# A change to a kernel

A Trainium2 kernel in Tile. Each change is traced through the code before it is run; then its result is given, and at the end why.

## The inputs

From the reference program:

~~~python
D_MODEL = 1024
BATCH = 1
SEQ = 256
DEPTH = 2
GRID_W = 64
CTX_LEN = 256
Q_BLOCK = 128
ROPE_BASE = 10000.0
EPS = 1e-6
DIFF_HEADS = 4
DIFF_HEAD_DIM = 64
DIFF_V_DIM = 2 * DIFF_HEAD_DIM
HYENA_WIDTH = 256
HYENA_ORDER = 2
HYENA_SHORT = 3
FILT_EMB = 33
FILT_HIDDEN = 64
DECAY_TARGET = 1e-2
FAST_DECAY = 0.3
SLOW_DECAY = 1.5
CONF_WIDTH = 256
CONF_KERNEL = 31
MLA_HEADS = 4
MLA_Q_RANK = 256
MLA_KV_RANK = 128
MLA_NOPE = 64
MLA_ROPE = 32
MLA_V = 64
MLA_SCALE = (MLA_NOPE + MLA_ROPE) ** -0.5
N_BRANCH = 4
N_EXPERTS = 16
EC_CAPACITY = 2
EXPERT_HIDDEN = 1024
DIFF_QK_W = DIFF_HEADS * 2 * DIFF_HEAD_DIM
DIFF_V_W = DIFF_HEADS * DIFF_V_DIM
HYENA_PROJ = (HYENA_ORDER + 1) * HYENA_WIDTH
CONF_PROJ = 2 * CONF_WIDTH
GATE_PROJ = N_BRANCH * D_MODEL
IN_SPLITS = (DIFF_QK_W, DIFF_QK_W, DIFF_V_W, HYENA_PROJ, CONF_PROJ, MLA_Q_RANK, MLA_KV_RANK, MLA_ROPE, GATE_PROJ)
BRANCH_WIDTHS = (DIFF_V_W, HYENA_WIDTH, CONF_WIDTH, MLA_HEADS * MLA_V)
~~~

The reference program's inputs, by name, type and shape:

~~~text
x: float32 [1, 256, 1024]
c: float32 [1, 1024]
ctx: float32 [1, 256, 1024]
c_ctx: float32 [1024]
ada_w: float32 [2, 1024, 6144]
ada_b: float32 [2, 6144]
norm_mix_g: float32 [2, 1024]
norm_ffn_g: float32 [2, 1024]
w_in: float32 [2, 1024, 7328]
diff_lambda: float32 [2, 4, 64]
diff_subln_g: float32 [2, 128]
hyena_short_w: float32 [2, 3, 768]
hyena_short_b: float32 [2, 768]
filt_w1: float32 [2, 33, 64]
filt_b1: float32 [2, 64]
filt_freq: float32 [2, 2, 64]
filt_w2: float32 [2, 64, 64]
filt_b2: float32 [2, 64]
filt_w3: float32 [2, 64, 1024]
hyena_skip: float32 [2, 2, 256]
conf_dw_w: float32 [2, 31, 256]
conf_ln_g: float32 [2, 256]
conf_ln_b: float32 [2, 256]
mla_q_norm_g: float32 [2, 256]
mla_kv_norm_g: float32 [2, 128]
mla_w_uq: float32 [2, 256, 384]
mla_w_ukv: float32 [2, 128, 512]
w_branch: float32 [2, 1280, 1024]
w_out: float32 [2, 1024, 1024]
w_router: float32 [2, 1024, 16]
w_exp_in: float32 [2, 16, 1024, 2048]
w_exp_out: float32 [2, 16, 1024, 1024]
final_norm_g: float32 [1024]
~~~

## The kernel

This version passes the check below. Parts that the changes do not touch are left out, as marked.

~~~python
import math
from contextlib import ExitStack
import numpy as np
import concourse.bass as bass
import concourse.tile as tile
from concourse import mybir
from concourse._compat import with_exitstack
F32 = mybir.dt.float32
F32R = mybir.dt.float32r
U32 = mybir.dt.uint32
AF = mybir.ActivationFunctionType
OP = mybir.AluOpType
AX = mybir.AxisListType
D = 1024
KC = 8
SEQ = 256
NT = 512
DEPTH = 2
GRID_W = 64
# ... lines 20 to 23 left out
CAP = 32
TAPS = 31
TWO_PI_HI = 6.28125
TWO_PI_MID = float(np.floor((2 * math.pi - TWO_PI_HI) * 2.0 ** 20) / 2.0 ** 20)
TWO_PI_LO = float(np.float32(2 * math.pi - TWO_PI_HI - TWO_PI_MID))
ROUND = 1.5 * 2.0 ** 23
_COLS = [("g_mix", 8), ("g_ffn", 8), ("short_w", 18), ("short_b", 6), ("conf_w", 2 * TAPS), ("ln_g", 2), ("ln_b", 2),
         ("qn_g", 2), ("kvn_g", 1), ("subln", 1), ("fb1", 1), ("fb2", 1), ("fr1", 1), ("fr2", 1), ("router", 128)]
_COFF, _n = {}, 0
for _k, _w in _COLS:
    _COFF[_k] = (_n, _w)
    _n += _w
NCL = _n
NCOL = DEPTH * NCL + 16
# ... lines 38 to 44 stand in the diff
        o[k] = (n, w)
        n += w
    return o, n
_OA, NTA = _offsets(_TA)
_OB, NTB = _offsets(_TB)
_OC, NTC = _offsets(_TC)
_OD, NTD = _offsets(_TD)
def _rope(rot):
    f = np.float32
    rows = SEQ // GRID_W
    row = np.repeat(np.arange(rows), GRID_W).astype(f)
    col = np.tile(np.arange(GRID_W), rows).astype(f)
    nf = rot // 4
    inv = (f(10000.0) ** (-np.arange(nf, dtype=f) / f(nf))).astype(f)
    ang = np.concatenate([row[:, None] * inv, col[:, None] * inv], axis=-1).astype(f)
    return np.cos(ang).astype(f).T, np.sin(ang).astype(f).T
def _tables():
# ... lines 62 to 71 left out
    cs, sn = _rope(64)
    b["cosd"] = np.tile(cs, (4, 1))
# ... lines 74 to 80 left out
    cs, sn = _rope(32)
    cm, sm = np.ones((128, 256)), np.zeros((128, 256))
    cm[64:80], cm[80:96] = cs, cs
# ... lines 84 to 86 left out
    for i in range(16):
        rm[80 + i, 64 + i] = -1.0
        rm[64 + i, 80 + i] = 1.0
    b["rm"] = rm
    n, n2 = SEQ, 2 * SEQ
    t = np.arange(n)
    f = np.arange(n)
    def chunks(m):
        return m.reshape(2, 128, n).transpose(1, 0, 2).reshape(128, 2 * n)
    ang = 2 * math.pi * ((t[:, None] * f[None, :]) % n2) / n2
# ... lines 97 to 107 stand in the diff
    c["ci"], c["si"] = chunks(ci), chunks(si)
# ... lines 109 to 115 stand in the diff
    z = np.concatenate([tl, np.cos(fr * w), -np.sin(fr * w)], axis=-1).astype(g)
    zt = np.zeros((128, 256))
    zt[:33] = z.T
    d["zt"] = zt
    out = []
    for tab, src in ((_TA, a), (_TB, b), (_TC, c), (_TD, d)):
        out.append(np.concatenate([np.asarray(src[k], np.float32) for k, _ in tab], axis=1))
    return out
_DBG = None
class Ev:
    def __init__(self, t=None):
        self.t = t
class Order:
# ... lines 129 to 131 left out
    def load(self, mb):
        self.dma = max(self.dma, self.t["pe"]) + mb * 2.95
        return self.dma + 2.0
    def run(self, gens):
        live = [[g, 0.0, None, None] for g in gens]
        while live:
            best = None
            for th in live:
                if th[2] is not None:
                    if th[2].t is None:
# ... lines 142 to 146 left out
                if best is None or th[1] < best[1]:
                    best = th
            assert best is not None, [th[0].__name__ for th in live]
# ... lines 150 to 166 left out
def _a(n):
    return 0.19 + n / 1200
def _d(n):
    return 0.07 + n / 960
def _q(n):
    return 0.1 + n / 480
@with_exitstack
def kernel_body(ctx: ExitStack, tc: tile.TileContext, x, ctxt, cols, skip, lamb, fng, ta, tb, tcn, td,
                       fw1, fw2, fw3, ada_w, ada_b, w_in, w_uq, w_ukv, w_branch, w_out, w_ei, w_eo, out):
    nc = tc.nc
    PS = bass.MemoryType.PSUM
    const = ctx.enter_context(tc.tile_pool(name="const", bufs=1))
# ... lines 179 to 187 left out
    def psc():
        return ps("psc", 3)
# ... lines 190 to 200 left out
    def tokens(t):
        return (ctxt if t < 2 else x)[(t % 2) * 128:(t % 2 + 1) * 128, :]
    tat = const.tile([128, NTA], F32, name="tat")
    nc.sync.dma_start(tat, ta)
    def dump(name, ap):
        if _DBG is not None:
            d = nc.dram_tensor("dbg_" + name, list(ap.shape), F32, kind="ExternalOutput").ap()
            _DBG.append("dbg_" + name)
            nc.sync.dma_start(d, ap.bitcast(F32) if ap.dtype == F32R else ap)
    def T(o, t, key):
        a, w = o[key]
# ... lines 212 to 215 left out
    ones = const.tile([128, 128], F32, name="ones")
    nc.vector.memset(ones, 1.0)
    mhalf = const.tile([128, 8], F32, name="mhalf")
    nc.vector.memset(mhalf, -0.5)
    def col(l, key):
        a, w = _COFF[key]
        return colt[:, l * NCL + a:l * NCL + a + w]
    def rsqrt(dst, src, scale):
        n = src.shape[-1]
        t = sm(n, "rsq")
        nc.vector.tensor_scalar(t, src, scale, EPS, op0=OP.mult, op1=OP.add)
        nc.gpsimd.tensor_tensor(dst, t, mhalf[:, :n], op=OP.pow)
# ... lines 228 to 233 left out
    nc.vector.scalar_tensor_tensor(cthv, cthv, 1.0, craw, op0=OP.add, op1=OP.mult)
# ... lines 235 to 244 left out
    nc.vector.tensor_reduce(lsv, lpv, axis=AX.X, op=OP.add)
    nc.scalar.activation(ls, ls, AF.Exp)
    nc.vector.tensor_tensor(lamt, lsv[:, :, 1], lsv[:, :, 0], op=OP.subtract)
    lam_init = [0.8 - 0.6 * math.exp(-0.3 * l) for l in range(DEPTH)]
    for l in range(DEPTH):
        nc.vector.tensor_scalar(lamt[:, l:l + 1], lamt[:, l:l + 1], -lam_init[l], None, op0=OP.add)
    S = Order()
    NT2 = 37
    def normed(t, dst, hrow):
        s2, ss = sm(2, "ss2"), sm(1, "ss")
        for n in range(2):
            nc.scalar.activation(psc(), hrow[:, n * 512:(n + 1) * 512], AF.Square, accum_out=s2[:, n:n + 1])
        nc.vector.tensor_tensor(ss, s2[:, 0:1], s2[:, 1:2], op=OP.add)
        r = sm(1, "rs")
        rsqrt(r, ss, 1.0 / D)
        nc.vector.tensor_scalar(dst, hrow, r, None, op0=OP.mult)
# ... lines 261 to 267 left out
    for l in range(DEPTH):
# ... lines 269 to 272 left out
        TQ = NT - q0
# ... lines 274 to 279 left out
        with ExitStack() as dctx:
# ... lines 281 to 283 left out
            dp = dctx.enter_context(tc.tile_pool(name=f"dense{l}", bufs=1))
            acc = dp.tile([128, KC, TQ], F32, name="acc")
            dctx.enter_context(tc.manual_schedule())
            def t2(name, dt=F32, w=512):
                return dp.tile([128, w], dt, name=name, tag="t2", bufs=NT2)
            def load2(src, name, w=512, parts=128):
                t = t2(name, w=w)
                nc.sync.dma_start(t[:parts], src)
                return t
            def split(hi, lo, src):
                nc.scalar.copy(hi, src)
                nc.vector.tensor_tensor(lo, src, hi.bitcast(F32), op=OP.subtract)
# ... lines 296 to 301 left out
            def modulation(lm, g, ahead, step, after=None):
                m = mods[lm]
                final = lm == DEPTH - 1
                if after is not None:
                    yield after
                ws = []
                def load(k):
                    for j in range(4):
                        c0 = g * 2048 + j * 512
                        ws.append(load2(ada_w[lm, k * 128:(k + 1) * 128, c0:c0 + 512], "aw"))
                    arr.append(S.load(1.0))
                arr = []
                for k in range(ahead):
                    load(k)
# ... lines 316 to 320 left out
                for k0 in range(0, KC, step):
                    yield arr[k0 + step - 1]
                    p = pt()
                    for k in range(k0, k0 + step):
                        for j in range(4):
                            nc.tensor.matmul(p[32 * j:32 * j + 32, :], scol[:, k, :], ws[4 * k + j], start=k == k0,
                                             stop=k == k0 + step - 1, tile_position=(0, 32 * j))
                    nc.vector.tensor_tensor(mg, p, mg if k0 else brow, op=OP.add)
                    e = yield {"pe": 1.0 * step, "dve": _d(512)}
                    for k in range(k0 + ahead, min(k0 + ahead + step, KC)):
                        load(k)
# ... lines 332 to 336 left out
                dst = m["B" if g == 0 else f"c{g}"]
                dv = dst.rearrange("p s (j q) -> p s j q", j=4)
                for s in range(2):
                    nc.vector.tensor_copy(dv[:, s].rearrange("p j q -> p q j"), pv[:, :, :, s])
                if g != 1:
                    gain, src, key = (m["A"], dst[:, :, 8:16], "g_mix") if g == 0 else (m["A2"], dst[:, :, 0:8], "g_ffn")
                    nc.vector.tensor_scalar(gain, src, 1.0, None, op0=OP.add)
                    nc.vector.tensor_tensor(gain, gain, col(lm, key)[:, None, :].to_broadcast([128, 2, KC]), op=OP.mult)
                e = yield {"pe": 0.5, "dve": 0.6}
                rows = []
                if g == 1:
                    yield df_done
                    for s in (1,) if final else (0, 1):
                        m2[s] = [t2("r2") for _ in range(2)]
                        rows += [(j, (selc, sell)[s], m2[s][j], 0.5) for j in range(2)]
                elif g == 2:
                    rows = [(2 + j, sell if final else sels, m["r5"][:, j * 512:(j + 1) * 512], 1.0) for j in range(2)]
                for j, sel, dst, scale in rows:
                    p = pt()
                    nc.tensor.matmul(p, sel[32 * j:32 * j + 32, :], mg[32 * j:32 * j + 32, :], start=True, stop=True,
                                     tile_position=(32 * j, 0))
                    nc.scalar.activation(dst, p, AF.Copy, scale=scale)
# ... lines 359 to 444 stand in the diff
                else:
                    done.t = e + 1.0
            u_ev = Ev()
            def tokens_in():
                xt = []
                for t in range(4):
                    halves = []
# ... lines 452 to 458 stand in the diff
                if l == 0:
                    yield arr
                xn = []
                for t in range(4):
                    s2, ss = sm(2, "ss2"), sm(1, "ss")
                    for n in range(2):
                        nc.scalar.activation(psc(), xt[t][n], AF.Square, accum_out=s2[:, n:n + 1])
                    nc.vector.tensor_tensor(ss, s2[:, 0:1], s2[:, 1:2], op=OP.add)
                    r = sm(1, "rs")
                    rsqrt(r, ss, 1.0 / D)
                    xs = xt[t] if l == 0 else [t2("xn") for _ in range(2)]
                    for n in range(2):
                        nc.vector.tensor_scalar(xs[n], xt[t][n], r, None, op0=OP.mult)
                    xn.append(xs)
                    e = yield {"act": 1.2, "dve": 0.2, "pool": 0.2}
                    e = yield {"dve": 0.7}
                yield e
                yield mods[l]["ev"][0]
                for k in range(KC):
                    p = pt()
                    for t in range(4):
                        nc.tensor.transpose(p[:, t * 128:(t + 1) * 128], xn[t][k // 4][:, (k % 4) * 128:(k % 4 + 1) * 128], ident)
                    u = t2("u")
                    for s in range(2):
                        nc.vector.tensor_scalar(u[:, s * 256:(s + 1) * 256], p[:, s * 256:(s + 1) * 256], modA[:, s, k:k + 1],
                                                modB[:, s, k:k + 1], op0=OP.mult, op1=OP.add)
                    nc.scalar.copy(uh[:, k, :], u)
                    (nc.vector if k % 2 else nc.gpsimd).tensor_tensor(ul[:, k, :], u, uh[:, k, :].bitcast(F32), op=OP.subtract)
                    e = yield {"pe": 0.5, "dve": 0.8, "act": 0.5, ("dve" if k % 2 else "pool"): 0.8}
                u_ev.t = e
            uu = [(uh[:, k, :], ul[:, k, :]) for k in range(KC)]
            ac = [None] * KC
            acc_ev = [Ev() for _ in range(KC)]
# ... lines 492 to 494 left out
            def stream(items):
                parts = {}
                raws, arr = {}, {}
                def load(j):
                    if j < len(items):
                        w = rt("wi")
                        src, c0 = items[j][0]
                        nc.sync.dma_start(w.rearrange("p (k c) -> p k c", k=KC),
                                          src.rearrange("(k p) c -> p k c", p=128)[:, :, c0:c0 + 256])
                        raws[j] = w.rearrange("p (k c) -> p k c", k=KC)
                        arr[j] = S.load(1.0)
                def cut(j, i):
                    hi, lo = (dp.tile([128, 1024], F32R, name=n, tag="wq", bufs=6) for n in ("wh", "wl"))
                    if items[j][1] == "t":
                        v = [x.rearrange("p (k c) -> p k c", k=KC) for x in (hi, lo)]
                        src = raws[j][:, :, i * 128:(i + 1) * 128]
                    else:
                        v = [x.rearrange("p (k c) -> p k c", k=4) for x in (hi, lo)]
                        src = raws[j][:, 4 * i:4 * i + 4, :]
                    split(v[0], v[1], src)
                    parts[j, i] = v
                CUT = {"act": _a(1024), "dve": _d(1024)}
                for j in range(RING):
                    load(j)
                yield arr[0]
# ... lines 520 to 523 left out
                for j, (src, kind, units, fn, evs) in enumerate(items):
                    nxt = [(j + 1, 0), (j + 1, 1)] if j + 1 < len(items) else []
                    if nxt and arr[j + 1] > S.t["pe"]:
                        yield arr[j + 1]
                    if kind == "t":
                        for m in range(2):
                            (wh, wl) = parts[j, m]
                            t0, tn = units
                            if fn is gate_out:
                                n = 0
                                while tg_n[0] >= TGMAX:
                                    yield S.t["pe"] + 1.0
# ... lines 536 to 549 left out
                            del parts[j, m]
                    else:
                        if fn is out_proj and j == len(items) - 4:
# ... lines 553 to 555 left out
                        lhs = ac if fn is out_proj else uu
                        p = None
                        for n, t in enumerate(units):
# ... lines 559 to 561 left out
                            tt = slice(t * 128, (t + 1) * 128)
                            if fn is out_proj:
                                tt = slice(t * 128 - q0, (t + 1) * 128 - q0)
                            mm3(pv, [(lhs[k][0][:, tt], lhs[k][1][:, tt], parts[j, k // 4][0][:, k % 4, :],
                                      parts[j, k // 4][1][:, k % 4, :]) for k in range(KC)])
# ... lines 567 to 572 left out
                        del parts[j, 0], parts[j, 1]
# ... lines 574 to 577 left out
                    load(j + RING)
            def gate_out(p, ev):
# ... lines 580 to 582 left out
                return {"act": _a(TQ)}
            def out_proj(p, evs, t):
                cc = slice(evs[1] * 256, evs[1] * 256 + 256)
                o = t2("yo", w=256)
                nc.vector.tensor_tensor(o, p, m2[t // 2][evs[1] // 2][:, (evs[1] % 2) * 256:(evs[1] % 2 + 1) * 256], op=OP.mult)
                nc.gpsimd.tensor_tensor(h[:, t, cc], h[:, t, cc], o, op=OP.add)
                return {"dve": _d(256), "pool": _q(256)}
            acc_n = [0] * KC
            def branch(i, os, k0, ready):
                nk = len(os)
                yield ready
                ws, arr = {}, {}
                def load(d2):
                    if d2 < 4:
                        ws[d2] = []
                        for k in range(0, nk, 2):
                            w = t2("wbr")
                            nc.sync.dma_start(w.rearrange("p (k c) -> p k c", k=2),
                                              w_branch[l, (k0 + k) * 128:(k0 + k + 2) * 128].rearrange("(k p) c -> p k c", p=128)
                                              [:, :, d2 * 256:(d2 + 1) * 256])
                            ws[d2].append(w)
                        arr[d2] = S.load(nk * 0.125)
                load(0)
                for d2 in range(4):
                    yield tg_ev[i, 2 * d2]
                    yield arr[d2]
                    bs = []
                    for w in ws.pop(d2):
# ... lines 611 to 613 left out
                        e = yield {"act": _a(512), "dve": _d(512)}
                    yield e
                    for m in range(2):
                        kd = d2 * 2 + m
                        yield tg_ev[i, kd]
                        if m:
                            load(d2 + 1)
# ... lines 621 to 623 left out
                        a = acc[:, kd, :]
# ... lines 625 to 627 left out
                        if acc_n[kd] == 1:
                            nc.vector.scalar_tensor_tensor(a, g, 1.0, p[:, :TQ], op0=OP.add, op1=OP.mult)
                            yield {"pe": nk * 3 * TQ * 0.00042, "dve": _d(TQ)}
                        else:
                            nc.vector.scalar_tensor_tensor(g, g, 1.0, p[:, :TQ], op0=OP.add, op1=OP.mult)
                            nc.gpsimd.tensor_tensor(a, a, g, op=OP.add)
                            e = yield {"pe": nk * 3 * TQ * 0.00042, "dve": _d(TQ), "pool": _q(TQ)}
                        if acc_n[kd] == 4:
                            ac[kd] = t2("ah", F32R, TQ), t2("al", F32R, TQ)
                            split(ac[kd][0], ac[kd][1], a)
                            acc_ev[kd].t = yield {"act": _a(TQ), "dve": _d(TQ)}
            def split_out(src):
                hi, lo = t2("oh", F32R, TQ), t2("ol", F32R, TQ)
                nc.scalar.copy(hi, src)
                nc.gpsimd.tensor_tensor(lo, src, hi.bitcast(F32), op=OP.subtract)
# ... lines 643 to 645 left out
            hy_done, k_ev = Ev(), Ev()
            o_hy, ks = [None] * 2, []
            sw, sb_ = col(l, "short_w"), col(l, "short_b")
            def short_conv(p, ev):
# ... lines 650 to 654 left out
                nc.vector.scalar_tensor_tensor(yv[:, :, 1:], zv[:, :, :255], sw[:, 3 * c:3 * c + 1], yv[:, :, 1:],
                                               op0=OP.mult, op1=OP.add)
                nc.vector.scalar_tensor_tensor(yv[:, :, :255], zv[:, :, 1:], sw[:, 3 * c + 2:3 * c + 3], yv[:, :, :255],
                                               op0=OP.mult, op1=OP.add)
                return {"act": _a(TQ), "dve": 2 * _d(TQ)}
            def hyena():
                yield hy_ev[4][0]
                ct = [load2(tcn[:, i * 512:(i + 1) * 512], "ct") for i in range(4)]
                S.load(1.0)
                cf, sf, ci, si = (c.rearrange("p (a f) -> p a f", a=2) for c in ct)
                if last:
                    for i in range(5):
                        ks.append(load2(kdram[i], "ks"))
                    k_ev.t = S.load(1.25)
                MF = 4 * 2.04 * 0.5 * F
                def to_tokens(c0, name):
                    r = []
                    for b in range(2):
                        p = pt()
                        for s in range(ns):
                            for c in range(2):
                                nc.tensor.transpose(p[:, s * 256 + c * 128:s * 256 + (c + 1) * 128],
                                                    hy_y[c0 + c][:, s * 256 + b * 128:s * 256 + (b + 1) * 128], ident)
# ... lines 678 to 692 left out
                for o in range(2):
                    yr, yi = [], []
                    for fc in range(2):
                        f0 = slice(fc * 128, (fc + 1) * 128)
                        pr, pi = psc(), psc()
# ... lines 698 to 864 left out
            def mla():
# ... lines 866 to 869 left out
                arr = S.load(1.0)
# ... lines 871 to 894 left out
                for hd in range(4):
                    p = psc()
                    nc.tensor.matmul(p[:64, :], wukv[:, hd * 128:hd * 128 + 64], kvT, start=True, stop=True)
                    nc.scalar.copy(km[hd][:64, :], p[:64, :])
                    nc.gpsimd.tensor_copy(km[hd][R3, :], krT[R3, :])
                    e = yield {"pe": 0.86, "act": _a(512), "pool": 0.8}
                mvt = [t2("mv") for _ in range(2)]
                wv_v = wukv.rearrange("p (h c) -> p h c", h=4)[:, :, 64:]
                for t in range(4):
                    p = psc()
                    nc.tensor.matmul(p[:, :256].rearrange("p (h c) -> p h c", h=4), kvT[:, t * 128:(t + 1) * 128], wv_v,
                                     start=True, stop=True)
                    nc.scalar.copy(mvt[t // 2][:, (t % 2) * 256:(t % 2 + 1) * 256], p[:, :256])
                    yield {"pe": 0.43, "act": _a(256)}
# ... lines 909 to 911 left out
                for c in range(2):
# ... lines 913 to 916 left out
                    nc.scalar.activation(o, p[:, :TQ], AF.Copy, scale=col(l, "qn_g")[:, c:c + 1])
                    cqT.append(o)
                    e = yield {"pe": 0.5 * F, "act": _a(TQ)}
                cq_n.clear()
                yield e
                qm = [t2("qm", w=TQ) for _ in range(4)]
                for hd in range(4):
                    p = psc()
                    for c in range(2):
                        nc.tensor.matmul(p[:96, :TQ], wuq[c][:, hd * 96:(hd + 1) * 96], cqT[c], start=c == 0, stop=c == 1)
                    nc.scalar.copy(qm[hd][:96, :], p[:96, :TQ])
                    e = yield {"pe": 1.72 * F, "act": _a(TQ)}
# ... lines 929 to 938 left out
                for i in range(len(units) + 1):
                    if i < len(units):
                        s, qc, nk, hd = units[i]
                        oc = slice(qc - q0, qc - q0 + 128)
# ... lines 943 to 948 left out
                    if i > 0:
                        s, qc, nk, hd = units[i - 1]
                        oc = slice(qc - q0, qc - q0 + 128)
# ... lines 952 to 965 left out
                        nc.vector.tensor_tensor(o.rearrange("p (h c) -> p h c", h=4),
                                                po[:, :256].rearrange("p (h c) -> p h c", h=4),
                                                rr_[:, :, None].to_broadcast([128, 4, 64]), op=OP.mult)
                        yield (yield {"pe": nk / 128 * 0.08, "dve": _d(256)})
# ... lines 970 to 973 left out
                        for c in range(2):
                            pv = p[:, c * 128:(c + 1) * 128]
                            hi, lo = o_ml[c]
                            nc.scalar.copy(hi[:, oc], pv)
                            nc.vector.tensor_tensor(lo[:, oc], pv, hi[:, oc].bitcast(F32), op=OP.subtract)
                        end = yield {"pe": 0.25, "act": 2 * _a(128), "dve": 2 * _d(128)}
                yield end
                ml_done.t = end
            kd, qd, vd = ([t2(n, w=w) for _ in range(4)] if False else [None] * 4 for n, w in (("kd", 512), ("qd", TQ), ("vd", 512)))
# ... lines 983 to 988 left out
            def qk_out(p, ev):
                which, i = ev[1]
                tn = NT if which == "k" else TQ
                dst = t2("qk", w=tn)
                (kd if which == "k" else qd)[i] = dst
                nc.scalar.copy(dst, p)
                return {"act": _a(tn)}
            def v_out(p, evs, t):
                if evs[1] == 0:
                    vd[t] = t2("vd")
                nc.scalar.copy(vd[t][:, evs[1] * 256:(evs[1] + 1) * 256], p)
                return {"act": _a(256)}
            def rope(which):
                evs, xs, o0 = (dk_ev, kd, 256) if which == "k" else (dq_ev, qd, 256 - q0)
                yield evs[0][0]
                if not rope_tab:
                    rope_tab.extend(load2(tb[:, _OB[k][0]:_OB[k][0] + _OB[k][1]], k, _OB[k][1]) for k in ("cosd", "sind", "rd"))
                    yield S.load(0.35)
                cosd, sind, rd = rope_tab
                for i in range(4):
                    yield evs[i][0]
                    v = xs[i][:, o0:]
                    p = psc()
# ... lines 1012 to 1015 left out
                    nc.gpsimd.tensor_tensor(v, v, t, op=OP.add)
                    rope_end[which] = yield {"pe": 0.43, "dve": _d(256), "pool": 2 * _q(256)}
# ... lines 1018 to 1020 left out
            nc.vector.tensor_scalar(gsub, col(l, "subln"), 1.0 - lam_init[l], None, op0=OP.mult)
            def diff():
# ... lines 1023 to 1030 left out
                for i in range(len(units) + 1):
                    if i < len(units):
                        s, qc, nk, hd = units[i]
                        oc = slice(qc - q0, qc - q0 + 128)
                        es = []
                        for c in range(2):
                            hs_ = slice(64 * c, 64 * c + 64)
# ... lines 1038 to 1045 left out
                        nc.vector.scalar_tensor_tensor(e0, e0, r0, e1, op0=OP.mult, op1=OP.add)
                        end = yield {"dve": 0.1 + _d(nk) * 1.6}
# ... lines 1048 to 1052 left out
                    if i > 0:
                        s, qc, nk, hd = units[i - 1]
                        oc = slice(qc - q0, qc - q0 + 128)
# ... lines 1056 to 1071 left out
                        nc.vector.tensor_reduce(ss, ov, axis=AX.X, op=OP.add)
                        r = sm(4, "rsd")
                        rsqrt(r, ss, 1.0 / 128)
                        e = yield {"pe": nk / 128 * 0.21, "act": _a(512), "dve": _d(512) + 0.1, "pool": 0.3}
                        yield e
                        nc.vector.tensor_tensor(ov, po.rearrange("p (h c) -> p h c", h=4),
                                                r[:, :, None].to_broadcast([128, 4, 128]), op=OP.mult)
                        yield (yield {"dve": _d(512)})
# ... lines 1080 to 1082 left out
                        for hh in range(4):
# ... lines 1084 to 1086 left out
                            nc.vector.scalar_tensor_tensor(lo[:, oc], pv, gsub, hi[:, oc].bitcast(F32),
                                                           op0=OP.mult, op1=OP.subtract)
                        end = yield {"pe": 0.5, "act": 4 * _a(128), "dve": 4 * _d(128)}
# ... lines 1090 to 1095 left out
            def qt(c0, fn, evs, t0, tn):
                return ((wl_, c0), "t", (t0, tn), fn, evs)
# ... lines 1098 to 1104 left out
            for b in range(2):
                items.append(qt(O_DQ + b * 256, qk_out, dq_ev[2 * b:2 * b + 2], q0, TQ))
            for b in range(2):
                items.append(((wl_, O_DV + b * 256), "n", range(4), v_out, dv_ev[b]))
            items += gates(2) + gates(3) + gates(0)
            items += [((w_out[l], n * 256), "n", tchunks, out_proj, [Ev(), n]) for n in range(4)]
            def residual():
                yield hy_done
                for t in range(4):
                    nc.sync.dma_start(h[:, t, :], tokens(t))
            gens = []
# ... lines 1116 to 1122 stand in the diff
                     branch(1, o_hy, 4, hy_done), branch(2, o_cf, 6, cf_done), branch(3, o_ml, 8, ml_done),
                     branch(0, o_df, 0, df_done)]
            def later():
                yield from modulation(l, 2, 1, 1, hy_done)
                if not last:
                    yield from modulation(l + 1, 0, 1, 1)
# ... lines 1129 to 1135 stand in the diff
            mp = mctx.enter_context(tc.tile_pool(name=f"moe{l}", bufs=1))
            nrow = ns * NE
            xn = mp.tile([128, 4, D], F32, name="xn2")
            for t in tchunks:
                normed(t, xn[:, t, :], h[:, t, :])
            hot = mp.tile([128, 2, ns, NE * CAP], F32, name="hot")
            ic = mp.tile([128, 2, ns * 4], F32, name="ic")
            with tc.tile_pool(name=f"route{l}", bufs=1) as rp:
                u2 = rp.tile([128, KC, TQ], F32, name="u2")
                for k in range(KC):
# ... lines 1146 to 1148 left out
                    for i, s in enumerate(streams):
                        nc.vector.tensor_scalar(u2[:, k, i * 256:(i + 1) * 256], p[:, i * 256:(i + 1) * 256], modA2[:, s, k:k + 1],
                                                modc1[:, s, 8 + k:9 + k], op0=OP.mult, op1=OP.add)
                rw = col(l, "router").rearrange("p (k e) -> p k e", e=NE)
                pl = psc()
# ... lines 1154 to 1161 left out
                nc.vector.tensor_reduce(mx, plv, axis=AX.X, op=OP.max)
                aff = rp.tile([128, nlt * NE], F32, name="aff")
                affv = aff.rearrange("p (o e) -> p o e", e=NE)
                nc.vector.tensor_tensor(affv, plv, mx[:, :, None].to_broadcast([128, nlt, NE]), op=OP.subtract)
                nc.scalar.activation(aff, aff, AF.Exp)
                rsm = rp.tile([128, nlt], F32, name="rsm")
                nc.vector.tensor_reduce(rsm, affv, axis=AX.X, op=OP.add)
                nc.vector.reciprocal(rsm, rsm)
                nc.vector.tensor_tensor(affv, affv, rsm[:, :, None].to_broadcast([128, nlt, NE]), op=OP.mult)
# ... lines 1171 to 1185 left out
                for j, v in enumerate((idxf, vals)):
                    vm = rp.tile([nrow, 4, CAP], F32, name=f"vm{j}")
                    nc.vector.tensor_tensor(vm, v[:, None, :].to_broadcast([nrow, 4, CAP]),
                                            e4m[:nrow, :, None].to_broadcast([nrow, 4, CAP]), op=OP.mult)
                    p = psc()
                    nc.tensor.matmul(p[:, :ns * 4], vm.rearrange("p a c -> p (a c)"), sel8[:nrow, :ns * 4], start=True, stop=True)
                    nc.vector.tensor_scalar(ic[:, j, :], p[:, :ns * 4], 0.5 if j else 1.0, None, op0=OP.mult)
                im = rp.tile([nrow, nrow, CAP], F32, name="im")
                nc.vector.tensor_tensor(im, idxf[:, None, :].to_broadcast([nrow, nrow, CAP]),
                                        ident[:nrow, :nrow, None].to_broadcast([nrow, nrow, CAP]), op=OP.mult)
                for s in range(ns):
                    p = psc()
                    nc.tensor.matmul(p, ones[:nrow, :], im[:, s * NE:(s + 1) * NE, :].rearrange("p a c -> p (a c)"),
# ... lines 1199 to 1201 left out
            M = ns * CAP
            xp = mctx.enter_context(tc.tile_pool(name=f"exp{l}", bufs=1))
            NCOLT = 128 // M
            for eg in range(4):
                xe = xp.tile([128, KC, 4, M], F32, name="xe", tag="xe", bufs=2)
                for i, s in enumerate(streams):
                    for k4 in range(2):
# ... lines 1209 to 1214 left out
                        for kk in range(4):
                            k = k4 * 4 + kk
                            nc.vector.tensor_scalar(xe[:, k, :, i * CAP:(i + 1) * CAP],
                                                    p[:, kk * 128:(kk + 1) * 128].rearrange("p (e c) -> p e c", e=4),
                                                    modA2[:, s, k:k + 1], modc1[:, s, 8 + k:9 + k], op0=OP.mult, op1=OP.add)
                ye = [xp.tile([128, D], F32, name=f"ye{i}", tag=f"ye{i}", bufs=2) for i in range(ns)]
                for e4 in range(4):
# ... lines 1222 to 1233 left out
                    if ns == 2:
                        pg, pu = pm(), pm()
                        for k in range(KC):
                            for o, dst in ((0, pg), (1024, pu)):
                                for j in range(NCOLT):
                                    nc.tensor.matmul(dst[j * M:(j + 1) * M, :], xe[:, k, e4, :],
                                                     wi[k][:, o + j * FW:o + (j + 1) * FW], start=k == 0, stop=k == KC - 1,
                                                     tile_position=(0, j * M))
                    else:
                        p = pm()
                        pg, pu = p[:, :256], p[:, 256:]
                        for k in range(KC):
                            wv = wi[k].rearrange("p (a f) -> p a f", a=2)
                            for j in range(NCOLT):
                                nc.tensor.matmul(p[j * M:(j + 1) * M, :].rearrange("p (a f) -> p a f", a=2), xe[:, k, e4, :],
                                                 wv[:, :, j * FW:(j + 1) * FW], start=k == 0, stop=k == KC - 1,
                                                 tile_position=(0, j * M))
                    a = xp.tile([128, FW], F32, name="ea", tag="ea", bufs=2)
                    nc.scalar.activation(a, pg, AF.Tanh, scale=0.5)
                    nc.vector.scalar_tensor_tensor(a, a, 1.0, pg, op0=OP.add, op1=OP.mult)
# ... lines 1254 to 1258 left out
                    nc.scalar.copy(aT, p[:, :FW])
                    py = psc()
                    n = 0
                    for q in range(NCOLT):
                        for c in range(FW // 128):
                            f = q * (FW // 128) + c
                            for j in range(NCOLT):
                                nc.tensor.matmul(py[j * M:(j + 1) * M, :FW], aT[:, c * 128 + q * M:c * 128 + (q + 1) * M],
                                                 wo[f // 2][:, f % 2, j * FW:(j + 1) * FW], start=n == 0, stop=n == 7,
                                                 tile_position=(0, j * M))
# ... lines 1269 to 1274 left out
                for i, s in enumerate(streams):
# ... lines 1276 to 1278 left out
                    for b in range(2):
                        for n in range(2):
                            p = psc()
                            nc.tensor.matmul(p, ot[:, b * 128:(b + 1) * 128], ye[i][:, n * 512:(n + 1) * 512],
                                             start=True, stop=True)
                            hv = h[:, s * 2 + b, n * 512:(n + 1) * 512]
                            nc.vector.tensor_tensor(hv, hv, p, op=OP.add)
    dump("hf", h)
# ... lines 1287 to 1289 left out
        for t in range(2):
            o = fpool.tile([128, D], F32, name="of", tag="of", bufs=2)
            normed(t, o, h[:, 2 + t, :])
            nc.vector.tensor_tensor(o, o, gr, op=OP.mult)
            nc.sync.dma_start(out[t * 128:(t + 1) * 128, :], o)
_INS = ["x", "ctxt", "cols", "skip", "lamb", "fng", "ta", "tb", "tc", "td", "fw1", "fw2", "fw3", "ada_w", "ada_b", "w_in",
        "w_uq", "w_ukv", "w_branch", "w_out", "w_ei", "w_eo"]
_OUTS = [((SEQ, D), "float32")]
def _chunk(a, n):
    return a.reshape(a.shape[0], n, 128).transpose(2, 0, 1)
# ... lines 1300 to 1308 stand in the diff
        "g_ffn": _chunk(i["norm_ffn_g"], 8),
        "short_w": i["hyena_short_w"].reshape(L, 3, 6, 128).transpose(3, 0, 2, 1).reshape(128, L, 18),
        "short_b": _chunk(i["hyena_short_b"], 6),
        "conf_w": i["conf_dw_w"].reshape(L, TAPS, 2, 128).transpose(3, 0, 2, 1).reshape(128, L, 2 * TAPS),
        "ln_g": _chunk(i["conf_ln_g"], 2),
        "ln_b": _chunk(i["conf_ln_b"], 2),
# ... lines 1315 to 1324 stand in the diff
    cc = np.stack([i["c_ctx"].reshape(8, 128), i["c"].reshape(8, 128)], axis=-1).transpose(1, 0, 2).reshape(128, 16)
    ta, tb, tcn, td = _tables()
    return {
        "x": i["x"].reshape(SEQ, D), "ctxt": i["ctx"].reshape(SEQ, D),
        "cols": np.concatenate([cols, cc], axis=1), "skip": i["hyena_skip"].reshape(L, 512),
        "lamb": i["diff_lambda"].reshape(L, 256), "fng": i["final_norm_g"], "ta": ta, "tb": tb, "tc": tcn, "td": td,
        "fw1": i["filt_w1"], "fw2": i["filt_w2"], "fw3": i["filt_w3"], "ada_w": i["ada_w"], "ada_b": i["ada_b"],
        "w_in": i["w_in"], "w_uq": i["mla_w_uq"], "w_ukv": i["mla_w_ukv"], "w_branch": i["w_branch"], "w_out": i["w_out"],
        "w_ei": i["w_exp_in"], "w_eo": i["w_exp_out"],
    }
def kernel(**inputs):
# ... lines 1336 to 1342 left out
    for name in _INS:
        a = np.ascontiguousarray(laid[name])
        arrays[f"in_{name}_dram"] = a
        args.append(nc.dram_tensor(f"in_{name}_dram", a.shape, _mybir.dt.from_np(a.dtype), kind="ExternalInput").ap())
    for i, (shape, dtype) in enumerate(_OUTS):
        dt = _mybir.dt.from_np(np.dtype(dtype))
        args.append(nc.dram_tensor(f"out_{i}_dram", shape, dt, kind="ExternalOutput").ap())
# ... lines 1350 to 1353 left out
~~~

## The check

Each version is built for the chip and then run in the instruction-level simulator with its race detector on. The run must end, and the outputs must be finite and agree with the reference within bounds. A version can fail by a data race, a semaphore race, a deadlock, NaN or inf, wrong values, a read of memory that it has not written, or a refusal by the build. The simulator fills memory that was never written with NaN and refuses most reads of bytes that still belong to an earlier tile. Tile gives a tile its slot at its first write; tiles of one tag take their slots in the order in which the code first writes them, while other ready work may be reordered; a deadlock over slots is found when the kernel is built. The race detector takes semaphore waits and drains, with what follows from them, as order. Queue order serves between TensorE's matmuls and transposes, except in the row-tile case below; on another engine it does not order a compute instruction's write after an earlier compute instruction's read, whatever the distance. It also counts as data races, when nothing orders them, two engines on one PSUM bank and 32-partition quadrant, reads included; two matmuls from different row tiles of one tiling mode into one bank and quadrant; and two Pool instructions in which different Q7 cores both read or both write the same 16 partitions, the cores being counted from each operand's start partition. A wait on an engine's compute instruction covers its earlier compute instructions. Most reads of SBUF or PSUM bytes last written under another tensor's name are refused, padding included.

## Change 1, to the kernel above

~~~diff
--- before.py
+++ after.py
@@ -38,7 +38,7 @@
 _TA = [("ident", 128), ("selc", 128), ("sell", 128), ("sels", 128), ("e4", 4), ("sel8", 8), ("iotar", 256), ("iotac", 2)]
 _TB = [("cosd", 256), ("sind", 256), ("rd", 128), ("cosm", 256), ("sinm", 256), ("rm", 96)]
 _TC = [("cf", 512), ("sf", 512), ("ci", 512), ("si", 512)]
-_TD = [("cb", 512), ("sb", 512), ("decay", 512), ("zt", 256)]
+_TD = [("decf", 512), ("decb", 512), ("zt", 256)]
 def _offsets(t):
     o, n = {}, 0
     for k, w in t:
@@ -97,11 +97,6 @@
     cf, sf = np.cos(ang), -np.sin(ang)
     sf[:, 0] = (-1.0) ** t
     c["cf"], c["sf"] = chunks(cf), chunks(sf)
-    angb = 2 * math.pi * (((t[:, None] + 1) * f[None, :]) % n2) / n2
-    cb, sb = np.cos(angb), np.sin(angb)
-    sb[:, 0] = (-1.0) ** (t + 1)
-    cb[n - 1], sb[n - 1] = 0.0, 0.0
-    d["cb"], d["sb"] = chunks(cb), chunks(sb)
     ci, si = np.cos(ang.T) * (2.0 / n2), -np.sin(ang.T) * (2.0 / n2)
     ci[0] = 1.0 / n2
     si[0] = ((-1.0) ** t) / n2
@@ -109,7 +104,8 @@
     g = np.float32
     tl = np.linspace(0.0, 1.0, n, dtype=g)[:, None]
     deltas = np.abs(np.linspace(math.log(1e-2) / 1.5, math.log(1e-2) / 0.3, 256, dtype=g))
-    d["decay"] = chunks(np.exp(-tl * deltas[None, :]).astype(g))
+    dec = np.exp(-tl * deltas[None, :]).astype(g)
+    d["decf"], d["decb"] = chunks(dec), chunks(np.roll(dec, 1, axis=0))
     bands = 16
     w = (g(2.0 * math.pi / n) * np.arange(n, dtype=g))[:, None]
     fr = np.linspace(1e-4, bands - 1, bands, dtype=g)[None, :]
@@ -359,86 +355,100 @@
                     e = yield {"pe": 0.86, "act": _a(512)}
                     yield e
                 m["ev"][g].t = e
-            def filters(lf, kt, done, after=None):
-                if after is not None:
-                    yield after
-                c0 = _OD["zt"][0]
-                zt = load2(td[:, c0:c0 + 256], "zt", 256)
-                w1 = load2(fw1[lf], "w1", 64, 33)
-                w2 = load2(fw2[lf], "w2", 64, 64)
-                w3 = [load2(fw3[lf, :, q * 512:(q + 1) * 512], "w3", parts=64) for q in range(2)]
+            ftab = {}
+            def filters(lf, kt, done):
+                fw, w3 = t2("fw"), t2("w3")
+                nc.sync.dma_start(fw[:33, 0:64], fw1[lf])
+                for q in range(2):
+                    nc.sync.dma_start(fw[:64, 64 + 64 * q:128 + 64 * q], fw2[lf])
+                    nc.sync.dma_start(w3[64 * q:64 * q + 64, :], fw3[lf, :, q * 512:(q + 1) * 512])
                 def table(src, off, key):
                     a, w = off[key]
-                    return load2(src[:, a:a + w], key).rearrange("p (a f) -> p a f", a=2)
-                decay = table(td, _OD, "decay")
-                arr = S.load(0.8)
-                cf, sf, cb, sb = table(tcn, _OC, "cf"), table(tcn, _OC, "sf"), table(td, _OD, "cb"), table(td, _OD, "sb")
+                    return load2(src[:, a:a + w], key, w)
+                if not ftab:
+                    ftab["zt"] = table(td, _OD, "zt")
+                    arr = S.load(0.5)
+                    ftab["dec"] = [table(td, _OD, k).rearrange("p (a f) -> p a f", a=2) for k in ("decf", "decb")]
+                    ftab["cs"] = [table(tcn, _OC, k).rearrange("p (a f) -> p a f", a=2) for k in ("cf", "sf")]
+                    S.load(1.0)
+                else:
+                    arr = S.load(0.3)
                 skr = t2("skr")
                 nc.sync.dma_start(skr, bass.AP(tensor=skip.tensor, offset=skip.offset + lf * 512, ap=[[0, 128], [1, 512]]))
-                S.load(1.25)
+                S.load(0.25)
                 yield arr
-                def sin_layer(w, rhs, b, fr, name):
+                def sin_layer(w, rhs, b, fr, dst):
+                    n = dst.shape[0]
                     p = psc()
-                    nc.tensor.matmul(p[:64, :256], w, rhs, start=True, stop=True)
-                    a, k = t2(name, w=256)[:64], t2("sink", w=256)[:64]
-                    nc.vector.tensor_scalar(a, p[:64, :256], b[:64], fr[:64], op0=OP.add, op1=OP.mult)
-                    nc.vector.tensor_scalar(k, a, 1.0 / (2 * math.pi), ROUND, op0=OP.mult, op1=OP.add)
+                    nc.tensor.matmul(p[:n, :256], w, rhs, start=True, stop=True)
+                    k = t2("sink", w=256)[:n]
+                    nc.vector.tensor_scalar(dst, p[:n, :256], b[:n], fr[:n], op0=OP.add, op1=OP.mult)
+                    nc.vector.tensor_scalar(k, dst, 1.0 / (2 * math.pi), ROUND, op0=OP.mult, op1=OP.add)
                     nc.vector.tensor_scalar(k, k, ROUND, None, op0=OP.subtract)
                     for c in (TWO_PI_HI, TWO_PI_MID, TWO_PI_LO):
-                        nc.vector.scalar_tensor_tensor(a, k, -c, a, op0=OP.mult, op1=OP.add)
-                    nc.vector.tensor_scalar(a, a, 3.1415925, -3.1415925, op0=OP.min, op1=OP.max)
-                    nc.scalar.activation(a, a, AF.Sin)
-                    return a
-                h1 = sin_layer(w1[:33, :], zt[:33, :], col(lf, "fb1"), col(lf, "fr1"), "h1")
+                        nc.vector.scalar_tensor_tensor(dst, k, -c, dst, op0=OP.mult, op1=OP.add)
+                    nc.vector.tensor_scalar(dst, dst, 3.1415925, -3.1415925, op0=OP.min, op1=OP.max)
+                    nc.scalar.activation(dst, dst, AF.Sin)
+                h1, h2 = t2("h1", w=256)[:64], t2("h2", w=257)
+                sin_layer(fw[:33, :64], ftab["zt"][:33, :], col(lf, "fb1"), col(lf, "fr1"), h1)
                 yield (yield {"pe": 0.5, "dve": 3.0, "act": 1.8})
-                h2 = sin_layer(w2[:64, :], h1, col(lf, "fb2"), col(lf, "fr2"), "h2")
-                yield (yield {"pe": 0.5, "dve": 3.0, "act": 0.5})
-                kt = kt or [t2("kt") for _ in range(5)]
-                hf = [t2("hf") for _ in range(4)]
-                ab = [t2("ab") for _ in range(4)]
-                for t in range(2):
-                    for q in range(2):
+                sin_layer(fw[:64, 64:192], h1, col(lf, "fb2"), col(lf, "fr2"), h2[:, 1:257])
+                nc.scalar.copy(h2[:, 0:1], h2[:, 256:257])
+                yield (yield {"pe": 0.5, "dve": 3.0, "act": 0.7})
+                hf = [[t2("hf") for _ in range(2)] for _ in range(2)]
+                ab = [[t2("ab") for _ in range(2)] for _ in range(2)]
+                for d in range(2):
+                    for t in range(2):
                         p = psc()
-                        nc.tensor.matmul(p, h2[:, t * 128:(t + 1) * 128], w3[q][:64], start=True, stop=True)
-                        nc.vector.tensor_tensor(hf[2 * t + q].rearrange("p (a c) -> p a c", a=2),
+                        c0 = 1 - d + t * 128
+                        for o in range(2):
+                            r = slice(64 * o, 64 * o + 64)
+                            nc.tensor.matmul(p[:, o * 256:(o + 1) * 256], h2[r, c0:c0 + 128], w3[r, d * 256:(d + 1) * 256],
+                                             start=True, stop=True, tile_position=(64 * o, 0))
+                        nc.vector.tensor_tensor(hf[d][t].rearrange("p (a c) -> p a c", a=2),
                                                 p.rearrange("p (a c) -> p a c", a=2),
-                                                decay[:, t, None, :].to_broadcast([128, 2, 256]), op=OP.mult)
-                        nc.scalar.activation(ab[2 * t + q], hf[2 * t + q], AF.Abs)
-                        e = yield {"pe": 0.86, "dve": _d(512), "act": _a(512)}
+                                                ftab["dec"][d][:, t, None, :].to_broadcast([128, 2, 256]), op=OP.mult)
+                        nc.scalar.activation(ab[d][t], hf[d][t], AF.Abs)
+                        e = yield {"pe": 0.5, "dve": _d(512), "act": _a(512)}
                 yield e
-                rs = [t2("rs") for _ in range(2)]
-                for q in range(2):
+                nc.gpsimd.memset(hf[1][0][0:1, :], 0.0)
+                for d in range(2):
                     p = psc()
                     for t in range(2):
-                        nc.tensor.matmul(p, ones, ab[2 * t + q], start=t == 0, stop=t == 1)
-                    nc.vector.reciprocal(rs[q], p)
+                        nc.tensor.matmul(p, ones, ab[d][t], start=t == 0, stop=t == 1)
+                    rs = t2("rs")
+                    nc.vector.reciprocal(rs, p)
                     for t in range(2):
-                        nc.gpsimd.tensor_tensor(hf[2 * t + q], hf[2 * t + q], rs[q], op=OP.mult)
-                    e = yield {"pe": 1.72, "dve": _d(512), "pool": 2 * _q(512)}
-                yield e
-                hv = [x.rearrange("p (d c) -> p d c", d=2) for x in hf]
+                        nc.gpsimd.tensor_tensor(hf[d][t], hf[d][t], rs, op=OP.mult)
+                    e = yield {"pe": 1.72, "dve": 3.3, "pool": 2 * _q(512)}
+                even = [t2("even") for _ in range(2)]
+                odd = [hf[1][t] for t in range(2)]
+                for t in range(2):
+                    nc.vector.tensor_tensor(even[t], hf[0][t], hf[1][t], op=OP.add)
+                    nc.gpsimd.tensor_tensor(odd[t], hf[0][t], hf[1][t], op=OP.subtract)
+                yield (yield {"dve": 2 * _d(512), "pool": 2 * _q(512)})
+                if kt is None:
+                    kt = [t2("kt") for _ in range(5)]
+                cf, sf = ftab["cs"]
+                pn = psc()
+                for t in range(2):
+                    nc.tensor.matmul(pn[0:1, :], sf[:, t, 0:1], even[t], start=t == 0, stop=t == 1)
                 for im in range(2):
                     for fc in range(2):
-                        f0 = slice(fc * 128, (fc + 1) * 128)
                         p = psc()
-                        tabs = (sf, sb) if im else (cf, cb)
-                        for o in range(2):
-                            i = 0
-                            for dr in range(2):
-                                for t in range(2):
-                                    nc.tensor.matmul(p[:, o * 256:(o + 1) * 256], tabs[dr][:, t, f0], hv[2 * t + o][:, dr, :],
-                                                     start=i == 0, stop=i == 3)
-                                    i += 1
+                        for t in range(2):
+                            nc.tensor.matmul(p, (sf if im else cf)[:, t, fc * 128:(fc + 1) * 128], (odd if im else even)[t],
+                                             start=t == 0, stop=t == 1)
                         if im == 0:
                             nc.vector.tensor_tensor(kt[fc], p, skr, op=OP.add)
                             if fc == 0:
                                 nc.gpsimd.tensor_copy(kt[4], kt[0])
+                                nc.vector.tensor_tensor(kt[4][0:1, :], pn[0:1, :], skr[0:1, :], op=OP.add)
                         else:
                             nc.scalar.copy(kt[2 + fc], p)
                             if fc == 0:
-                                nc.vector.tensor_tensor(kt[4][0:1, :], p[0:1, :], skr[0:1, :], op=OP.add)
                                 nc.vector.memset(kt[2][0:1, :], 0.0)
-                        e = yield {"pe": 3.45, "dve": _d(512)}
+                        e = yield {"pe": 1.72, "dve": _d(512)}
                 if done is None:
                     for i in range(5):
                         nc.sync.dma_start(kdram[i], kt[i])
@@ -452,7 +462,8 @@
                     for n in range(2):
                         hs = h[:, t, n * 512:(n + 1) * 512]
                         if l == 0:
-                            hs = load2(tokens(t)[:, n * 512:(n + 1) * 512], "xt")
+                            hs = acc[:, 2 * t + n, :]
+                            nc.sync.dma_start(hs, tokens(t)[:, n * 512:(n + 1) * 512])
                         halves.append(hs)
                     xt.append(halves)
                     arr = S.load(0.5) if l == 0 else 0.0
@@ -1116,7 +1127,7 @@
             if l == 0:
                 hs = h.rearrange("p t (a c) -> p (t a) c", a=2)
                 ks.extend(hs[:, i, :] for i in range(5))
-                gens += [tokens_in(), filters(0, ks, k_ev), modulation(0, 0, 4, 2)]
+                gens += [tokens_in(), filters(0, ks, k_ev), filters(1, None, None), modulation(0, 0, 4, 2)]
             else:
                 gens += [tokens_in()]
             gens += [hyena(), mla(), rope("k"), rope("q"), diff(),
@@ -1129,7 +1140,7 @@
                 yield from modulation(l, 1, 1, 1)
             gens += [later(), conformer(), stream(items)]
             if l == 0:
-                gens += [filters(1, None, None, hy_done), residual()]
+                gens += [residual()]
             S.run(gens)
         dump(f"h{l}", h)
         with ExitStack() as mctx:
@@ -1300,9 +1311,10 @@
 def _layout(i):
     L = DEPTH
     f = np.float32
-    def pad64(a):
+    def twice64(a):
         o = np.zeros((128, L, 1), f)
         o[:64, :, 0] = a.T
+        o[64:] = o[:64]
         return o
     parts = {
         "g_mix": _chunk(i["norm_mix_g"], 8),
@@ -1315,10 +1327,10 @@
         "qn_g": _chunk(i["mla_q_norm_g"], 2),
         "kvn_g": _chunk(i["mla_kv_norm_g"], 1),
         "subln": _chunk(i["diff_subln_g"], 1),
-        "fb1": pad64(i["filt_b1"]),
-        "fb2": pad64(i["filt_b2"]),
-        "fr1": pad64(i["filt_freq"][:, 0]),
-        "fr2": pad64(i["filt_freq"][:, 1]),
+        "fb1": twice64(i["filt_b1"]),
+        "fb2": twice64(i["filt_b2"]),
+        "fr1": twice64(i["filt_freq"][:, 0]),
+        "fr2": twice64(i["filt_freq"][:, 1]),
         "router": i["w_router"].reshape(L, 8, 128, NE).transpose(2, 0, 1, 3).reshape(128, L, 128),
     }
     cols = np.concatenate([parts[k] for k, _ in _COLS], axis=2).reshape(128, L * NCL)
~~~

### Trace

1. Hunks in order.
 - `_TD` becomes decf, decb, zt. The cb/sb tables go, and `decb` is `np.roll(dec, 1)`.
 - `filters` is rewritten. It uses t2 tiles fw, w3, h1, h2 (257 wide), hf, ab, rs, even, kt and a shared `ftab`, plus psc banks p and pn. Its w3 product becomes pairs of 64-row matmuls.
 - `tokens_in` at l == 0 loads `tokens(t)`, that is ctxt and x, into `acc[:, 2 * t + n, :]`.
 - `filters(1, ...)` moves to the head of `gens`, and its `hy_done` wait goes.
 - `_layout`: `pad64` becomes `twice64`, filling partitions 64-127 of fb1, fb2, fr1, fr2.

2. Tables. Does dropping cb/sb keep the spectrum? The old backward term used angle (t+1)f, with row 255 zeroed. The new one shifts time by one: `c0 = 1 - d + t * 128` gives columns 1..128 and 129..256 for d=0, and 0..127 and 128..255 for d=1. Column 0 holds column 256, which is time 255. `np.roll` by 1 puts dec[255] in row 0, which matches. Old sf was -sin and sb was +sin, so the imaginary part is sf·(hf − hb), and `odd` is that subtraction. The real part uses `even`. Column 0 of sf is (-1)^t, and old sb column 0 was (-1)^(t+1), so the Nyquist row is sf[:,0]·even, which is what `pn` takes. The values agree.

3. Normalisation. Does the zeroed row drop out of the sum? `AF.Abs` writes ab[1][0] before `nc.gpsimd.memset(hf[1][0][0:1, :], 0.0)`, and the old sum also counted time 255. The memset follows the Abs read of hf across engines, and Tile's access history orders that. Equal sums.

4. Layout of the w3 product. `w3[64 * q:64 * q + 64, :]` holds fw3 columns q*512 to q*512+511, and `d * 256` picks a direction. The output column block `o * 256` is the order. The old hf[2t+q] held order q with directions in its halves, so the regrouping is consistent.

5. Sine layers. Who writes h2 rows 64-127? fw columns 64-127 and 128-191 both receive fw2, so the second layer has stationary [64, 128] and fills 128 partitions. Bias and frequency there come from `twice64`, which copies rows 0-63 down. `h2[:, 1:257]` is written before `nc.scalar.copy(h2[:, 0:1], h2[:, 256:257])`. The first layer reads only fw[:33, :64] and zt[:33]. No unwritten byte is read in these lines.

6. The row-tiled pair. The lines are:
 `p = psc()`
 `for o in range(2): r = slice(64 * o, 64 * o + 64)`
 `nc.tensor.matmul(p[:, o * 256:(o + 1) * 256], h2[r, c0:c0 + 128], w3[r, d * 256:(d + 1) * 256], start=True, stop=True, tile_position=(64 * o, 0))`.
 First trip (d=0, t=0): o=0 uses array rows 0-63 (tile position (0, 0)) and writes columns 0-255 on 128 partitions. o=1 uses rows 64-127 (tile position (64, 0)) and writes columns 256-511 on the same 128 partitions. 512 fp32 are 2048 bytes, one bank, so both matmuls write the same bank in all four quadrants.
 Is anything between them that orders one after the other? The two are consecutive TensorE instructions. The vector multiply that reads p comes after both, and `yield` separates only one (d, t) trip from the next. Tile's own deps give two TensorE instructions queue order only. The check says queue order does not serve across row tiles, and it counts two matmuls from different row tiles of one mode into one bank and quadrant as a race. Disjoint columns do not help: the Trainium skill's PSUM page reports different row tiles colliding per bank × quadrant, and quotes the vendor leaving the synchronization to software. The other three trips (d=0, t=1), (d=1, t=0) and (d=1, t=1) repeat the pattern, each with its own `psc()` tile, so it occurs four times per `filters` call and eight times in all.
 Could a wait fall between them by chance? The second matmul's operands, h2 and w3, were also operands of the first, apart from their row halves. The w3 halves come from separate DMAs, but a wait on a DMA orders the second matmul after that DMA and not after the first matmul. On later trips both DMAs have already been waited for. Nothing closes the suspicion.

7. For contrast, the modulation rows also use `tile_position=(32 * j, 0)`, but there `p = pt()` stands inside the `for j` loop, so each row tile has its own bank. The column-tiled matmuls `tile_position=(0, 32 * j)` write different quadrants. Neither line covers step 6.

8. pn. `pn[0:1, :]` has M=1 over the full K. It is read by the vector add in the im=0, fc=0 trip, before the next yield. psc has 3 slots: pn and one p at that point fit. The second matmul has start False on the same row and columns, so it accumulates properly.

9. The acc move. `acc` is [128, KC, TQ] and 2*t+n runs 0..7. With `q0` zero at l == 0, TQ is 512; the line setting q0 is left out. The loaded tokens are normalised in place, transposed, and later overwritten by `branch` writes to acc[:, kd, :]. Those writes after the transposes are tracked by Tile. Tables `ftab` are filled by filters(0), which stands first in `gens`; filters(1) then reads the dictionary.

10. Slots. NT2 is 37 for tag t2. Early holders include 16 ada tiles, 5 tables, and per filter fw, w3, skr, h1, h2, sink, 4 hf, 4 ab, rs and 2 even. The 8 xt tiles no longer count. Two filters interleaved are tight, but the interleaving is set by `Order`, partly left out, so a slot cycle can neither be shown nor excluded.

11. Weighing. The arithmetic, layouts and written bytes hold up. A slot cycle would be met at build, but nothing printed forces one. The row-tile pair is met on every schedule, from the first `filters` call, with no wait between its members. The forecast is that the race detector reports the two w3 matmuls writing one PSUM bank.

Verdict before the run: it fails with a data race (chance of passing: 5 in 100).

### Result

The version failed with a data race.

~~~text
PsumBankConflict: PSUM bank conflict (core 0): PE WRITE(psc_346) and the earlier PE WRITE(psc_346) both use PSUM bank 0, partitions 0-31, and nothing orders them: the earlier instruction is PE instruction #13 and engine PE is only synchronized with PE instructions through #3. PSUM collision: two Tensor Engine matmuls from different row tiles (stationary operands at SBUF partitions 0 and 64, tiling mode 64x128) write the same PSUM bank quadrant (partitions 0-127 and 0-127) without ordering. The PE array runs different row tiles of one tiling mode concurrently; on trn2 this is NRT error 1004 (PSUM_COLLISION) at 4 or more fp32 columns per matmul and silently wrong sums at 1-2 columns.
Prior Instruction I-347 :  PE Matmult wait:S[Activation_49]>=13 out=[dt.float32@psc_346_set:[[512, 128], [1, 256]]] in=[dt.float32@w3_138_set:[[512, 64], [1, 256]], dt.float32@h2_263_set+1:[[257, 64], [1, 128]]] start_tensor_calc=True stop_tensor_calc=True tile_size=(64, 128) tile_position=(0, 0) 
Current Instruction I-348 :  PE Matmult out=[dt.float32@psc_346_set+256:[[512, 128], [1, 256]]] in=[dt.float32@w3_138_set+32768:[[512, 64], [1, 256]], dt.float32@h2_263_set+16449:[[257, 64], [1, 128]]] start_tensor_calc=True stop_tensor_calc=True tile_size=(64, 128) tile_position=(64, 0)  update:S[PE_49]+=2
~~~

## Trying a fix

Step 6 found this fault. I-347 and I-348, tile positions (0, 0) and (64, 0), are its pair: columns 0 and 256 of psc_346, unordered beyond PE #3. Giving each `o` its own `psc()` bank supplies separation; step 7's lines need no mending.

~~~diff
--- before.py
+++ after.py
@@ -400,13 +400,12 @@
                 for d in range(2):
                     for t in range(2):
-                        p = psc()
                         c0 = 1 - d + t * 128
                         for o in range(2):
                             r = slice(64 * o, 64 * o + 64)
-                            nc.tensor.matmul(p[:, o * 256:(o + 1) * 256], h2[r, c0:c0 + 128], w3[r, d * 256:(d + 1) * 256],
+                            p = psc()
+                            nc.tensor.matmul(p[:, :256], h2[r, c0:c0 + 128], w3[r, d * 256:(d + 1) * 256],
                                              start=True, stop=True, tile_position=(64 * o, 0))
-                        nc.vector.tensor_tensor(hf[d][t].rearrange("p (a c) -> p a c", a=2),
-                                                p.rearrange("p (a c) -> p a c", a=2),
-                                                ftab["dec"][d][:, t, None, :].to_broadcast([128, 2, 256]), op=OP.mult)
+                            nc.vector.tensor_tensor(hf[d][t][:, o * 256:(o + 1) * 256], p[:, :256],
+                                                    ftab["dec"][d][:, t, :], op=OP.mult)
                         nc.scalar.activation(ab[d][t], hf[d][t], AF.Abs)
                         e = yield {"pe": 0.5, "dve": _d(512), "act": _a(512)}
~~~

Two live `psc` tiles never share a bank, and a reused bank waits for the vector multiply that read the earlier product, so both row tiles are ordered wherever they meet. The multiply writes the same halves of `hf[d][t]` with the same decay. Each trip now takes two of three `psc` slots, but each frees without a yield. The t2 slots already passed the build. The main risk is a later fault that the early stop hid. Chance of passing: 82 in 100.

The patched version passed the check.

The pass confirms the cure: the two row tiles now write separate banks, their overlap stays allowed, and the values agree with the reference, though the patched version was not run on a chip. It gives up the single 512-column multiply, since each trip issues two of 256 columns, while the yield still declares `_d(512)`. The printed code shows no other place to mend. How close the three `psc` slots came to blocking is not shown.

## Why change 1 failed

The rule is in the stated check and in the Trainium skill's PSUM page: different row tiles of one tiling mode may not write one bank and quadrant unordered, and disjoint columns do not help.

Before the change the product `h2[:, t * 128:(t + 1) * 128]` by `w3[q][:64]` used one row tile only, starting at partition 0, and each `q` took its own `psc()`.

A chip would be harmed too: each matmul writes 256 fp32 columns, and the PSUM page measured error 1004 from 4 up. The failing kernel was not run on a chip.

The trace in hindsight. The forecast was right, and step 6 decided it. Its counts hold: four pairs per `filters` call, eight over two calls; the message reports only the first. Step 9 has one false detail: `filters(0)` does not stand first in `gens`; it is second, after `tokens_in()`, though still ahead of `filters(1)`, which is what the step needs.

Step 10 rested on left-out lines of `Order`. The failing version already reached the simulator, so its build found no slot cycle, and the patched version built and ran to the end, which settles that doubt for both. Step 9 rested on the left-out `q0`. The failing run stopped before any comparison with the reference; the patched version keeps the tables, layouts and normalisation of steps 2 to 5 and passed, which supports that arithmetic.

To carry over. When a change splits a matmul into row tiles by `tile_position=(64 * o, 0)`, check that the tiles' outputs lie in different PSUM banks or different 32-partition quadrants, or that the later matmul waits for the earlier one; disjoint columns of one bank and quadrant are not enough.
